# A change to a kernel

A Trainium2 kernel in raw Bass. Each change is traced through the code before it is run; then its result is given, and at the end why.

## The inputs

From the reference program:

~~~python
D_MODEL = 1024
BATCH = 1
SEQ = 256
DEPTH = 1
ATTN_HEADS = 8
HEAD_DIM = D_MODEL // 16
ATTN_WIDTH = ATTN_HEADS * HEAD_DIM
ROPE_DIM = HEAD_DIM // 4
ROPE_THETA = 500000.0
MOBA_BLOCK = 256
MOBA_TOP_K = 3
QUERY_CHUNK = 64
POOL_WINDOWS = (2, 4, 8, 16)
POOL_GROUPS = len(POOL_WINDOWS)
POOL_WIDTH = D_MODEL // 2
POOL_GROUP_DIM = POOL_WIDTH // POOL_GROUPS
N_BRANCHES = 2
IN_WIDTH = 3 * ATTN_WIDTH + POOL_WIDTH + N_BRANCHES * D_MODEL
D_FF = 2816
CONV_WIDTH = 3
EPS = 1e-6
NEG_INF = -1e30
DEPTH_2 = 2
MLA_HEADS = 8
MLA_NOPE = 64
MLA_ROPE = 32
MLA_V = 64
Q_LORA = 384
KV_LORA = 256
ROPE_BASE = 10000.0
DSA_HEADS = 8
DSA_DIM = 64
IDX_HEADS = 8
IDX_DIM = 32
TOPK_MAX = 256
D_MIX = MLA_HEADS * MLA_V + DSA_HEADS * DSA_DIM
N_EXPERTS = 16
N_GROUPS = 4
EXPERTS_PER_GROUP = N_EXPERTS // N_GROUPS
TOP_K_EXPERTS = 2
GROUP_SCORE_K = 2
D_FF_EXPERT = 512
ALPHA = (2.0 * DEPTH_2) ** 0.25
BETA = (8.0 * DEPTH_2) ** -0.25
Q_BLOCK = 128
LN_EPS = 1e-5
RMS_EPS = 1e-6
def setup_inputs(seed=0):
    out = dict(first_inputs(seed))
    for name, value in second_inputs(seed + 1).items():
        if name != "x":
            out[name + "_2"] = value
    return out
def setup_inputs(seed=0):
    import zlib
    import numpy as np
    out = dict(_drawn_inputs(seed))
    spreads = {}
    factors = {'norm_mix_g': 3.395,
     'q_norm_g': 8.0,
     'k_norm_g': 8.0,
     'norm_ffn_g': 2.992,
     'conv_b': 3.099,
     'q_norm_g_2': 8.0,
     'kv_norm_g_2': 8.0,
     'router_bias_2': 4.12}
    for name, (base, spread) in spreads.items():
        noise = np.random.default_rng([zlib.crc32(name.encode()), seed]).standard_normal(out[name].shape)
        drawn = base * np.exp(spread * noise) if base else spread * noise
        out[name] = __import__('jax').numpy.asarray(drawn.astype(out[name].dtype))
    for name, factor in factors.items():
        out[name] = (out[name] * factor).astype(out[name].dtype)
    return out
~~~

## The kernel

This version passes the check below. Parts that the changes do not touch are left out, as marked.

~~~python
from contextlib import ExitStack
import numpy as np
import concourse.bass as bass
from concourse import mybir
F32 = mybir.dt.float32
F32R = mybir.dt.float32r
BF16 = mybir.dt.bfloat16
ACT = mybir.ActivationFunctionType
ALU = mybir.AluOpType
AX = mybir.AxisListType
P = 128
SEQ, D = 256, 1024
HALVES = SEQ // P
DC = D // P
HEADS, HD = 8, 64
# ... lines 16 to 29 left out
IDX_HEADS, IDX_D = 8, 32
# ... lines 31 to 37 left out
AT_IK = AT_IQ + IDX_HEADS * IDX_D
AT_IW = AT_IK + IDX_D
# ... lines 40 to 99 left out
SEMAPHORES = """x_in0 x_in1 first_high first_in gains_in conv_in tables_in router_in ln_in out_stored
# ... lines 101 to 110 left out
 in_saved0 in_saved1 qup_saved0 qup_saved1 kv_saved0 kv_saved1 pads_zero
 kr_spread turned_a copied_q copied_k stage_zero staged turned_b copied_even copied_odd
 idx_scores idx_relu idx_added idx_masked vector_step
# ... lines 114 to 132 left out
    for half in range(HALVES):
        q = half * P + np.arange(P)
        at = half * SEQ
# ... lines 136 to 157 left out
    both = np.stack([gain, shift]).astype(np.float32)
# ... lines 159 to 161 left out
class Waits:
    def __init__(self, eng, sems):
        self.eng, self.sems, self.count = eng, sems, {}
    def next(self, name, k=1):
        self.count[name] = self.count.get(name, 0) + k
        self.eng.wait_ge(self.sems[name], self.count[name])
    def skip(self, name, k=1):
        self.count[name] = self.count.get(name, 0) + k
    def upto(self, name, n):
        if n > 0:
            self.eng.wait_ge(self.sems[name], n)
def build(nc, A, out):
    ctx = ExitStack()
    with ctx:
        def sb(name, shape, dt=F32):
            return ctx.enter_context(nc.sbuf_tensor(name, shape, dt))
        S = {name: ctx.enter_context(nc.semaphore(name)) for name in SEMAPHORES}
        bank = [ctx.enter_context(nc.psum_tensor(f"bank{i}", [P, 512], F32)) for i in range(8)]
# ... lines 180 to 208 left out
        logit = sb("logit", [P, 2, SEQ])
# ... lines 210 to 219 left out
        with nc.sbuf_tensor("hi", [P, RING, SLAB], F32R) as hi, \
                nc.sbuf_tensor("lo", [P, RING, SLAB], F32R) as lo, \
                nc.sbuf_tensor("act_r", [P, 2 * 2 * 2 * SEQ], F32R) as act_r, \
                nc.sbuf_tensor("gates", [P, 2 * DC, SEQ], F32) as gates:
# ... lines 224 to 239 left out
        before, one = marks[:, 0:P], marks[:, P:P + 1]
# ... lines 241 to 260 left out
        T_DQ, T_DK, T_IK, T_IQ = 0, 4, 6, 10
        sparse_t = gates[:, 0:12, :]
# ... lines 263 to 294 left out
            return lambda width: tile[:, n % RING, 0:k * width].rearrange("p (k n) -> p k n", k=k)
        ring_slots = [moe_w[:, RING * part + i, :] for i in (2, 0, 1) for part in range(2)]
        moe_slots = [early_w[:, i, :] for i in range(2)] + [wide_b[:]] + [raw[:, i, :] for i in range(RING)]
        moe_slots += [attention_slot[:], flat[:, 2 * FFE:2 * FFE + SLAB]] + ring_slots[0:2]
        moe_slots += [xn[:].rearrange("p a n -> p (a n)")] + ring_slots[2:]
        moe_slots += [q_t[:].rearrange("p h t -> p (h t)"), k_t[:].rearrange("p h t -> p (h t)"), wide_a[:]]
        KEYS_SLOT, RAW_SLOT, ATTENTION_SLOT, FIRST_RING, XN_SLOT, RING_SLOT, QK_SLOT, GAIN_SLOT = 2, 3, 3 + RING, 8, 10, 11, 15, 17
        LATE_SLOTS = (KEYS_SLOT, FIRST_RING, FIRST_RING + 1, QK_SLOT, QK_SLOT + 1, XN_SLOT)
        def last_in_slot(slot):
            return uses_of(slot)[-1]
        def use_in_slot(m):
            return uses_of(moe_slot(m)).index(m)
        def apart_from_ring(n):
            return n >= S_BLOCK2 and (n - S_BLOCK2) % PER_LAYER == L_O + 3
        def high(n):
            return q_r[:] if apart_from_ring(n) else hi[:, n % RING, :]
        def low(n):
            return k_r[:] if apart_from_ring(n) else lo[:, n % RING, :]
        def count(n, j=None, per=0):
            return n if j is None else j * per + n
        def layer_base(layer):
            return S_BLOCK2 + layer * PER_LAYER
        def wait_slab(eng, name, n, j=None, per=0):
            eng.wait_ge(S[name], count(n + 1, j, per))
        def wait_raw(eng, n, j=None, per=0):
            eng.wait_ge(S[f"raw_in{n % RING}"], 16 * count(n // RING + 1, j, per // RING))
        def wait_slot(eng, name, n, j=None, per=0):
            if (j is not None or n >= RING) and not apart_from_ring(n):
                eng.wait_ge(S[name], count(n - RING + 1, j, per))
        def moe_wait(eng, layer, name, n):
            eng.wait_ge(S[name], layer * MOE_COUNTS[name] + n)
        def further_rounds(eng, layer):
            eng.wait_ge(S["rounds_known"], layer + 1)
            return eng.value_load(rounds[0:1, 0:1], min_val=0, max_val=SEQ // SLOTS - 1)
        def late_experts(eng, more, earlier, body):
            with eng.If(more > 0):
                with eng.Fori(0, more) as rr:
                    if earlier is not None:
                        rr = rr + earlier
                    with eng.Fori(0, EXPERTS) as e:
                        body(e, rr * EXPERTS + e)
            return more
        def fm_bank(n, low=False):
            return bank[(0 if low else 8 - FM_BANKS) + n % FM_BANKS]
        TURN_B = (5, 2, 3, 4)
        QUP_BANKS = (4, 2)
# ... lines 341 to 346 stand in the diff
        N_STEPS = 2 * HEADS + 3
        def gate_groups_by(step):
            beside = (N_GATE - GATES_ALONE) * GATE_GROUPS - GROUPS_AHEAD - GROUPS_BEHIND
            return GATES_ALONE * GATE_GROUPS + GROUPS_AHEAD + beside * (step + 1) // N_STEPS
        def heads_of(i, part):
            at = part * SEQ
            if i < 2:
                return xs[:, 2 * i:2 * i + 2, at:at + SEQ], bank[6 + i][:].rearrange("p (c t) -> p c t", c=2)
            at += (i - 2) * P
            return xs[:, 4:8, at:at + P], bank[2 + i][:].rearrange("p (c t) -> p c t", c=4)
        def q_turned(i):
            return bank[2 - 2 * (i % 2)]
        def k_turned(i):
            return bank[3 - 2 * (i % 2)]
        def prob_bias(i, keys):
            return spare[:, (i % 4) * SEQ:(i % 4) * SEQ + keys]
        out_banks = [[bank[6], bank[7]], [bank[0], bank[1]]]
        block = ctx.enter_context(nc.Block())
        @block.sync
        def _(sp):
            def load(n, src, j=None, per=0):
                k, width = src.shape[1], src.shape[2]
                if j is not None or n >= RING:
                    sp.wait_ge(S["lo_done"], count(n - RING + 1, j, per))
                dst = raw[:, n % RING, 0:k * width].rearrange("p (k n) -> p k n", k=k)
                sp.dma_start(dst, src).then_inc(S[f"raw_in{n % RING}"], 16)
            def rows_of(w, k0, k, c0, width):
                return w[k0 * P:(k0 + k) * P, c0:c0 + width].rearrange("(k p) n -> p k n", p=P)
            w_in, w_up, w_down = A["w_in"][0], A["w_up"][0], A["w_down"][0]
            for i in range(HALVES):
                sp.dma_start(x[:, i, :], A["x"][0, i * P:(i + 1) * P, :]).then_inc(S[f"x_in{i}"], 16)
            sp.dma_start(ident, A["constants"][:, C_ID:C_MASK]).then_inc(S["first_in"], 16)
            for g in range(2):
                for i in range(4):
                    load(S_QK + 4 * g + i, rows_of(w_in, 2 * i, 2, D * g, D))
            for i in range(8):
                load(S_GATE + i, rows_of(w_in, 0, DC, 2 * D + 256 * i, 256))
            for i in range(2):
                load(S_BA + i, rows_of(A["w_branch_attn"][0], 0, 4, 512 * i, 512))
            for i in range(2):
                load(S_BP + i, rows_of(A["w_branch_pool"][0], 0, 4, 512 * i, 512))
            for i in range(4):
                load(S_OUT + i, rows_of(A["w_out"][0], 2 * i, 2, 0, D))
            up_steps = w_up.rearrange("(k p) (s j n) -> s j p k n", p=P, s=2, j=N_FF)
            down_steps = w_down.rearrange("(j k p) n -> j p k n", p=P, k=2)
            load(S_FFN, up_steps[0, 0])
# ... lines 393 to 402 left out
            for layer in range(LAYERS):
# ... lines 404 to 423 left out
                def moe_load(m, src):
# ... lines 425 to 427 left out
                    elif m == KEYS_SLOT:
# ... lines 429 to 431 left out
                    elif m < ATTENTION_SLOT:
                        sp.wait_ge(S["lo_done"], b + L_O + 2 + m - RAW_SLOT)
                    elif m < FIRST_RING:
                        sp.wait_ge(S["weighted"], 2 * HEADS * (2 * layer + 3))
                    elif m < XN_SLOT:
                        sp.wait_ge(S["slab_used"], b + L_O + 1)
                    elif m == XN_SLOT:
                        sp.wait_ge(S["heads_turned"], 4 * (layer + 1))
                    elif m < QK_SLOT:
                        sp.wait_ge(S["slab_used"], b + L_O + 2 + (m - RING_SLOT) // 2)
                    elif m < GAIN_SLOT:
                        sp.wait_ge(S["slab_used"], b + L_O + 4)
                    elif m == GAIN_SLOT:
                        return
                    elif m >= MOE_SLOTS:
# ... lines 447 to 475 left out
        def _(pool):
# ... lines 477 to 509 left out
            for layer in range(LAYERS):
# ... lines 511 to 538 left out
                for v in range(4):
                    nc.gpsimd.tensor_copy(stage[:, :, 2 + v, IDX_D * v:IDX_D * (v + 1)],
                                          proj[:, :, AT_IK:AT_IK + IDX_D]).then_inc(S["staged"], 1)
# ... lines 542 to 545 left out
                w.next("qup_saved0", 2)
                w.next("qup_saved1", 2)
# ... lines 548 to 565 left out
        def _(act):
# ... lines 567 to 626 left out
            def feature_major(chunks, gain=None, low=False, to=xs):
                for b in range(0, chunks, 2):
# ... lines 629 to 633 left out
                    else:
                        for c in range(k):
                            nc.scalar.activation(to[:, b + c, 0:SEQ], src[:, c, :], ACT.Copy,
                                                 scale=vec[:, gain(b + c):gain(b + c) + 1]).then_inc(S["fm_hi"], 1)
                    fm[0] += 1
            units = [0]
            def attention(after=None):
                base = units[0]
                def exps(i):
                    act.wait_ge(S["logits"], base + i + 1)
                    w.upto("flipped", base + i - 1)
                    keys = P * (i // HEADS + 1)
                    nc.scalar.activation(prob[:, i % 2, 0:keys], logit[:, i % 2, 0:keys], ACT.Exp,
                                         bias=row_min[:, i:i + 1], scale=-1.0,
                                         accum_out=row_sum[:, i:i + 1]).then_inc(S["probs"], 1)
                def turned(i):
                    act.wait_ge(S["flipped"], base + i + 1)
                    w.upto("weighted", base + i - 1)
# ... lines 652 to 725 left out
            for g in range(GROUPS):
                nc.scalar.activation(xs[:, 4 + g, 0:SEQ], bank[6 + g // 2][:, (g % 2) * SEQ:(g % 2 + 1) * SEQ],
                                     ACT.Copy, scale=vec[:, V_PS + g:V_PS + g + 1]).then_inc(S["mixed_hi"], 1)
# ... lines 729 to 746 left out
            def ffn_step(n, par, j, jj=None):
                first = jj is None
                split_hi(n + 2, jj, 6)
                for side in (0, 1):
                    act.wait_ge(S["slab_used"], count(n + side + 1, jj, 6))
                    if not first:
                        act.wait_ge(S["act_lo"], j)
                    for c in range(2):
                        at = j * 2 + side * FFC + c
                        nc.scalar.activation(y[:, side, c, :], bank[side][:, c * SEQ:(c + 1) * SEQ], ACT.Identity,
                                             bias=conv[:, TAPS, bass.ds(at, 1)],
                                             scale=conv[:, 2, bass.ds(at, 1)]).then_inc(S["tap2"], 1)
                    if side == 0:
                        split_hi(n + 3, jj, 6)
                act.wait_ge(S["taps_g"], j * 2 + 2)
                nc.scalar.activation(y[:, 0, :, :], y[:, 0, :, :], ACT.Silu).then_inc(S["silu_done"], 1)
                if not first:
                    split_hi(n + 4, jj, 6)
                act.wait_ge(S["act_ready"], j + 1)
                nc.scalar.copy(act_s[:, par, :, 0:SEQ], y[:, 1, :, :]).then_inc(S["act_hi"], 1)
            ffn_step(S_FFN, 0, 0)
            with act.Fori(0, (N_FF - 1) // 2) as jj:
                for s in range(2):
                    ffn_step(S_FFN_LOOP + 3 * s, (1 + s) % 2, jj * 2 + (1 + s), jj)
            split[0] = S_BLOCK2 + 1
            splits_to(S_BLOCK2 + L_IN + 1)
            earlier = None
            for layer in range(LAYERS):
                b = layer_base(layer)
                feature_major(DC)
                splits_to(b + L_IN_B + 1)
                save_half(b + L_IN + 2, "in_saved0",
                          [(proj[:, 0, IN_WIDTH * i:IN_WIDTH * (i + 1)], bank[i][:, 0:IN_WIDTH]) for i in range(2)])
                parts = [(i, at, n) for at, n in ((0, Q_LORA), (AT_KVA, KV_LORA)) for i in range(HALVES)]
                w.next("in_saved0", 2)
                for k in (0, 2, 1, 3):
                    i, at, n = parts[k]
                    if k == 1:
                        w.next("in_saved1", 2)
                    nc.scalar.activation(xn[:, i, at:at + n], proj[:, i, at:at + n], ACT.Square,
                                         accum_out=stat[:, 0, k:k + 1]).then_inc(S["squares_summed"], 1)
                w.skip("in_saved0", 1)
                w.skip("in_saved1", 1)
                splits_to(b + L_QUP + 1)
                save_half(b + L_IN_B + 1, "in_saved0", [(proj[:, 0, AT_DK:IN2], bank[6][:, 0:IN_B_WIDTH])])
                def turned_b(at):
                    act.wait_ge(S["turned_b"], 4 * layer + at + 1)
                    nc.scalar.copy(sparse_t[:, 2 * TURN_B[at]:2 * TURN_B[at] + 2, :],
                                   bank[6][:].rearrange("p (c t) -> p c t", c=2)).then_inc(S["copied_even"], 1)
# ... lines 796 to 804 stand in the diff
                                bank[QUP_BANKS[i]][:, 0:4 * MLA_D].rearrange("p (h d) -> p h d", h=4))])
                feature_major(QC + KVC, lambda c: V_QA + QC * layer + c if c < QC else V_KVA + KVC * layer + c - QC,
                              low=True, to=low_x)
                w.next("gain_sums")
                nc.scalar.copy(route[:, 4, :], bank[6][:, sums_at]).then_inc(S["copied_even"], 1)
                splits_to(b + L_UK)
                turned_b(0)
                w.next("pads_zero", 2)
                save_qup(0)
                turned_b(2)
                splits_to(b + L_UV)
                for i in range(N_IDX):
                    idx_relu(i)
                    if i >= IDX_HEADS:
                        split_quarter(b + L_DQ + (i - IDX_HEADS) // 4, i % 4)
                    if i + 1 == IDX_AFTER_QUP:
                        save_qup(1)
                    if i + 1 == IDX_AFTER_UK:
                        save_half(b + L_UK, "kv_saved0",
                                  [(k_up[:, 0, :, 0:HD], bank[0][:].rearrange("p (h d) -> p h d", h=HEADS))])
                    if i + 1 == IDX_AFTER_UV:
                        save_half(b + L_UV, "kv_saved0", [(value[:, 0, :], bank[4][:])])
                for i in range(4):
                    w.next("turned_a")
                    nc.scalar.copy(q_t[:, 2 * i:2 * i + 2, :], q_turned(i)[:].rearrange("p (c t) -> p c t", c=2))\
                        .then_inc(S["copied_q"], 1)
                    w.skip("turned_a")
                def sparse_queries(i):
                    wait_slab(act, "slab_used", b + L_DQ + i)
                    nc.scalar.copy(sparse_t[:, T_DQ + 2 * i:T_DQ + 2 * i + 2, :],
                                   bank[6 + i][:].rearrange("p (c t) -> p c t", c=2)).then_inc(S["copied_even"], 1)
                def splits_beside(i):
                    if 4 <= i < 8:
                        split_quarter(b + L_O, i - 4)
                    if i == 12:
                        sparse_queries(0)
                    if 13 <= i < 17:
                        split_quarter(b + L_O + 1, i - 13)
                attention(after=splits_beside)
                sparse_queries(1)
                def heads_high(i):
                    act.wait_ge(S["heads_turned"], 4 * layer + i + 1)
                    dst, src = heads_of(i, 0)
                    nc.scalar.copy(dst, src).then_inc(S["heads_high"], 1)
                def heads_beside(i):
                    if i in (2, 3):
                        heads_high(i - 2)
# ... lines 852 to 873 left out
                def rows_high(half):
                    act.wait_ge(S["rstd_ready"], ROOTS_EARLIER + ROOTS_PER_LAYER * layer + 2 + half)
                    w.next("ln_centred", 2)
                    for i in range(2):
                        nc.scalar.activation(row_chunks(0, half, i), x_chunks(half, i), ACT.Copy,
                                             scale=stat[:, 2, half:half + 1]).then_inc(S["rows_hi"], 1)
# ... lines 880 to 893 left out
                nc.scalar.activation(route[:, 0, :], route[:, 5, :], ACT.Exp, scale=-1.0).then_inc(S["router_exp"], 1)
# ... lines 895 to 897 left out
                def with_gains(dst, src, chunk):
                    gain, shift = (columns[:, layer, 1, g, chunk:chunk + 1] for g in range(2))
                    return nc.scalar.activation(dst, src, ACT.Identity, scale=gain, bias=shift)
# ... lines 901 to 915 left out
                def out_copied(e):
# ... lines 917 to 921 left out
                    nc.scalar.activation(expert_out[:, 0, :], from_[:], ACT.Copy, scale=slot_gate[:, e % 2:e % 2 + 1])\
# ... lines 923 to 945 left out
                def late_expert(e, t):
# ... lines 947 to 957 left out
                    nc.scalar.activation(late_out[:, 0, :], bank[2][:], ACT.Copy, scale=slot_gate[:, 0:1])\
# ... lines 959 to 965 left out
        def _(dve):
# ... lines 967 to 1018 left out
            def attention(scale, col, sparse=False, before=None, after=None, at_end=None, save_later=False):
                base = units[0]
                def logits(i):
                    half, h = divmod(i, HEADS)
                    keys = P * (half + 1)
                    m = mask[:, half, 0:keys]
                    if sparse:
                        m = prob_bias(i, keys)
                        w.upto("logits", base + i - 3)
                        nc.vector.scalar_tensor_tensor(out=m, in0=dist[:, half, 0:keys],
                                                       scalar=SLOPES[h] / scale, in1=sel_score[:, half, 0:keys],
# ... lines 1030 to 1032 left out
                    w.upto("probs", base + i - 1)
                    nc.vector.tensor_tensor_reduce(logit[:, i % 2, 0:keys], bank[i % 2][:, 0:keys], m, -scale, 3e38,
                                                   ALU.add, ALU.min, row_min[:, i:i + 1]).then_inc(S["logits"], 1)
                def save(half):
# ... lines 1037 to 1041 left out
                    tt(xn[:, half, col:col + WIDTH].rearrange("p (h d) -> p h d", h=HEADS),
# ... lines 1043 to 1350 left out
            def add_to_x(first, half, last):
                for i in range(2):
                    if half and i:
                        wait_slab(dve, "slab_used", last)
                    elif i == 0:
# ... lines 1356 to 1392 left out
                    if side == 0:
                        split_lo(n + 3, jj, 6)
                dve.wait_ge(S["silu_done"], j + 1)
                dve.wait_ge(S["taps_v"], j * 2 + 2)
                tt(y[:, 1, :, :], y[:, 0, :, :], y[:, 1, :, :], ALU.mult).then_inc(S["act_ready"], 1)
                if not first:
                    split_lo(n + 4, jj, 6)
                dve.wait_ge(S["act_hi"], j + 1)
                tt(act_s[:, par, :, SEQ:2 * SEQ], y[:, 1, :, :], act_s[:, par, :, 0:SEQ].bitcast(F32), ALU.subtract)\
                    .then_inc(S["act_lo"], 1)
            ffn_step(S_FFN, 0, 0)
            with dve.Fori(0, (N_FF - 1) // 2) as jj:
                for s in range(2):
                    ffn_step(S_FFN_LOOP + 3 * s, (1 + s) % 2, jj * 2 + (1 + s), jj)
            split[0] = S_BLOCK2 + 1
            splits_to(S_BLOCK2 + L_IN + 1)
            for i in range(HALVES):
                add_to_x(4, i, S_BLOCK2 - 1)
            earlier = None
            for layer in range(LAYERS):
                b = layer_base(layer)
                feature_major(DC)
                splits_to(b + L_IN_B + 1)
                save_half(b + L_IN + 2, "in_saved1",
                          [(proj[:, 1, IN_WIDTH * i:IN_WIDTH * (i + 1)], bank[2 + i][:, 0:IN_WIDTH]) for i in range(2)])
                mean_square([(0, 2, Q_LORA), (2, 2, KV_LORA)], EPS_RMS, 2 * HALVES)
                w.next("rstd_ready")
                for p_, (at, n) in enumerate(((0, Q_LORA), (AT_KVA, KV_LORA))):
                    for i in range(HALVES):
                        nc.vector.tensor_scalar(xn[:, i, at:at + n], proj[:, i, at:at + n],
                                                stat[:, 2, 2 * p_ + i:2 * p_ + i + 1], None, ALU.mult)\
                            .then_inc(S["normed"], 1)
                splits_to(b + L_QUP + 1)
                save_half(b + L_IN_B + 1, "in_saved1", [(proj[:, 1, AT_DK:IN2], bank[7][:, 0:IN_B_WIDTH])])
                w.next("in_saved1", 3)
                w.next("in_saved0", 3)
                nc.vector.tensor_scalar(idx_w[:], proj[:, :, AT_IW:IN2], IDX_HEADS ** -0.5, None, ALU.mult)\
                    .then_inc(S["idx_masked"], 1)
                def turned_b(at):
                    dve.wait_ge(S["turned_b"], 4 * layer + at + 1)
                    nc.vector.tensor_copy(sparse_t[:, 2 * TURN_B[at]:2 * TURN_B[at] + 2, :],
                                          bank[7][:].rearrange("p (c t) -> p c t", c=2)).then_inc(S["copied_odd"], 1)
                score = sel_score
                def idx_add(i):
                    half, h = divmod(i, IDX_HEADS)
                    keys = P * (half + 1)
                    dst = score[:, half, 0:keys]
# ... lines 1440 to 1449 stand in the diff
                    save_half(b + L_QUP + i, "qup_saved1",
                              [(q_up[:, 1, 4 * i:4 * i + 4, 0:MLA_D],
                                bank[QUP_BANKS[i] + 1][:, 0:4 * MLA_D].rearrange("p (h d) -> p h d", h=4))])
                feature_major(QC + KVC, lambda c: V_QA + QC * layer + c if c < QC else V_KVA + KVC * layer + c - QC,
                              low=True, to=low_x)
                splits_to(b + L_UK)
                turned_b(1)
                w.next("pads_zero", 2)
                save_qup(0)
                turned_b(3)
                splits_to(b + L_UV)
                w.next("idx_masked")
                def causal(half):
                    dst = score[:, half, 0:P * (half + 1)]
                    tt(dst, dst, mask[:, half, 0:P * (half + 1)], ALU.add).then_inc(S["idx_masked"], 1)
                for i in range(N_IDX):
                    idx_add(i)
                    if i == IDX_HEADS:
                        causal(0)
                    if i + 1 == IDX_AFTER_QUP:
                        save_qup(1)
                    if i + 1 == IDX_AFTER_UK:
                        save_half(b + L_UK, "kv_saved1",
                                  [(k_up[:, 1, :, 0:HD], bank[1][:].rearrange("p (h d) -> p h d", h=HEADS))])
                    if i + 1 == IDX_AFTER_UV:
                        save_half(b + L_UV, "kv_saved1", [(value[:, 1, :], bank[5][:])])
                for i in range(4):
                    w.next("turned_a", 2)
                    nc.vector.tensor_copy(k_t[:, 2 * i:2 * i + 2, :], k_turned(i)[:].rearrange("p (c t) -> p c t", c=2))\
                        .then_inc(S["copied_k"], 1)
                assert KEEP // 8 == HEADS
                def largest(i):
                    half = i // HEADS
                    if i % HEADS == 0:
                        w.next("idx_masked")
                    if i:
                        w.next("vector_step")
                    nc.vector.max(best, score[:, half, 0:P * (half + 1)]).then_inc(S["vector_step"], 1)
                def take(i):
                    dst = score[:, i // HEADS, 0:P * (i // HEADS + 1)]
                    w.next("vector_step")
                    nc.vector.match_replace(dst, best, dst, TAKEN).then_inc(S["vector_step"], 1)
                    if i == 1:
                        causal(1)
                def selection():
                    w.next("vector_step")
                    for half in range(HALVES):
                        keys = P * (half + 1)
                        dst = score[:, half, 0:keys]
                        nc.vector.tensor_scalar(dst, dst, TAKEN * 0.5, -NEG, ALU.is_le, ALU.mult).then_inc(S["vector_step"], 1)
                    w.next("vector_step", HALVES)
                    for half in range(HALVES):
                        keys = P * (half + 1)
                        dst = score[:, half, 0:keys]
                        nc.vector.scalar_tensor_tensor(out=dst, in0=dst, scalar=NEG, in1=mask[:, half, 0:keys],
# ... lines 1505 to 1519 left out
                def column_added(half, c):
                    if c == 0:
                        w.next("left_out" if half else "half_out")
                    elif half:
# ... lines 1524 to 1632 left out
        def _(pe):
            w = Waits(pe, S)
            mm = nc.tensor.matmul
# ... lines 1636 to 1638 left out
            def turn_pair(b, chunks, src, low):
                w.upto("fm_lo", fm[0] - FM_BANKS + 1)
# ... lines 1641 to 1646 left out
            def feature_major(chunks, src, ahead=DC, low=False):
# ... lines 1648 to 1651 left out
                def chunk_there(c):
                    if c % 2 == 0:
# ... lines 1654 to 1656 left out
                        w.upto("fm_lo", first + c // 2 + 1)
                return chunk_there
            def fm_ready():
                w.upto("fm_lo", fm[0])
# ... lines 1661 to 1671 left out
            def feature_major_by_half(src, there):
                first = fm[0]
                w.upto("fm_lo", first)
# ... lines 1675 to 1682 left out
                def chunk_there(c):
                    if c % 2 == 0:
                        w.upto("fm_lo", first + c // 2 + 1)
                return chunk_there
            def products(out_, lhs_hi, lhs_lo, rhs_hi, rhs_lo, first, last):
                mm(out_, lhs_hi, rhs_hi, start=first, stop=False)
                mm(out_, lhs_lo, rhs_hi, start=False, stop=False)
                return mm(out_, lhs_hi, rhs_lo, start=False, stop=last)
# ... lines 1691 to 1733 left out
            def feature_slab(n, k_chunks, columns, banks, chunk=0, j=None, per=0, ready=None):
                wait_slab(pe, "lo_done", n, j, per)
                wh, wl = (slab_of(t, n, k_chunks)(columns) for t in (hi, lo))
                for c in range(columns // P):
                    dst = banks[c // 2][:, (c % 2) * SEQ:(c % 2 + 1) * SEQ]
                    for k in range(k_chunks):
# ... lines 1740 to 1742 left out
                        col = slice(c * P, (c + 1) * P)
                        mm(dst, wh[:, k, col], x_hi, start=k == 0, stop=False)
                        mm(dst, wh[:, k, col], x_lo, start=False, stop=False)
                        ins = mm(dst, wl[:, k, col], x_hi, start=False, stop=k == k_chunks - 1)
                ins.then_inc(S["slab_used"], 1)
            units = [0]
            def attention(q, k, v, beside=None):
                base, n = units[0], 2 * HEADS
                def score(i):
# ... lines 1752 to 1754 left out
                    keys = P * (half + 1)
                    mm(bank[i % 2][:, 0:keys], q(h, half), k(h)[:, 0:keys], start=True, stop=True)\
# ... lines 1757 to 1764 left out
                def weigh(i):
                    half, h = divmod(i, HEADS)
                    pe.wait_ge(S["probs_turned"], base + i + 1)
                    for c in range(half + 1):
                        ins = mm(bank[4 + half][:, h * HD:(h + 1) * HD], prob_t[:, i % 2, c, :], v(h, c),
# ... lines 1770 to 1783 left out
            def busy(n, to):
                for _ in range(n):
                    mm(to[:], zeros[:], zeros[:, 0:1].broadcast_to([P, 512]), start=True, stop=True)
            def open_acc():
                for half in range(HALVES):
                    for i in range(2):
                        mm(acc[half][i][:], zeros[:], zeros[:, 0:1].broadcast_to([P, 512]), start=True, stop=False)
# ... lines 1791 to 1808 left out
            for g in range(GROUPS):
                dst = bank[4 + g // 2][:, (g % 2) * SEQ:(g % 2 + 1) * SEQ]
                for half in range(HALVES):
                    ins = mm(dst, vu[:, half, WIDTH + g * P:WIDTH + (g + 1) * P], band[:, g, half, :],
# ... lines 1813 to 1817 left out
            for b in range(4):
                for c in range(2):
                    for half in range(HALVES):
                        at = c * SEQ + half * P
                        col = (2 * b + c) * P
                        ins = turn(bank[(6, 7, 4, 5)[b]][:, at:at + P], qk[:, half, col:col + P])
# ... lines 1824 to 1826 left out
            def gates_to(n):
                while gate_group[0] < n:
# ... lines 1829 to 1837 left out
                    mm(dst, wh, x_hi, start=k == 0, stop=False)
                    mm(dst, wh, x_lo, start=False, stop=False)
                    ins = mm(dst, wl, x_hi, start=False, stop=k == DC - 1)
# ... lines 1841 to 1858 left out
            for g in range(GROUPS):
                ins = mm(bank[6 + g // 2][:, (g % 2) * SEQ:(g % 2 + 1) * SEQ], w_pool[:, g, :], pooled[:, g, :],
# ... lines 1861 to 1881 left out
            with pe.Fori(0, (N_FF - 1) // 2) as jj:
                for s in range(2):
                    n, j = S_FFN_LOOP + 3 * s, jj * 2 + (1 + s)
                    pe.wait_ge(S["taps_g"], j * 2)
                    feature_slab(n, DC, 256, [bank[0]], j=jj, per=6)
                    pe.wait_ge(S["taps_v"], j * 2)
                    feature_slab(n + 1, DC, 256, [bank[1]], j=jj, per=6)
                    down(n + 2, s, j, jj)
            down(S_BLOCK2 - 1, 0, N_FF, last=True)
            earlier = None
            for layer in range(LAYERS):
                b = layer_base(layer)
                if layer:
                    fm_chunk = feature_major_by_half(lambda c, half: x[:, half, c * P:(c + 1) * P],
                                                     by_columns(HALVES * (layer - 1)))
                else:
                    w.next("x_updated", 8)
                    fm_chunk = feature_major(DC, lambda c, half: x[:, half, c * P:(c + 1) * P], ahead=4)
                token_major(b + L_IN, 2, IN_CHUNKS[0], [IN_WIDTH] * 2, halves4, ready=fm_chunk, close=False)
                token_major(b + L_IN + 2, 1, IN_CHUNKS[2], [IN_WIDTH] * 2, halves4, chunk=DC - IN_CHUNKS[2], ready=fm_chunk,
                            open_=False)
                token_major(b + L_IN_B, 2, DC // 2, [IN_B_WIDTH], [[bank[6]], [bank[7]]])
                w.next("normed", 2 * HALVES)
                fm_chunk = feature_major(QC + KVC, lambda c, half: xn[:, half, c * P:(c + 1) * P], ahead=4, low=True)
                def sparse_src(c, half):
                    if c < T_IQ:
                        return stage[:, half, c - T_DK, :]
                    return proj[:, half, AT_IQ + (c - T_IQ) * P:AT_IQ + (c - T_IQ + 1) * P]
                def turn_b(at):
                    w.upto(("copied_even", "copied_odd")[at % 2], (5 * layer + 1, 2 * layer)[at % 2] + at // 2)
                    for c in range(2):
                        for half in range(HALVES):
                            col = c * SEQ + half * P
                            ins = turn(bank[6 + at % 2][:, col:col + P], sparse_src(2 * TURN_B[at] + c, half))
                    ins.then_inc(S["turned_b"], 1)
                groups, scored = [0], [0]
                def qup_first():
                    groups[0] += 1
                    if groups[0] == HALVES * QC // 2:
                        w.next("staged", 6)
                        turn_b(0)
                        turn_b(1)
                def idx_score():
                    i = scored[0]
                    scored[0] += 1
                    if i == 0:
                        w.next("copied_even", 3)
# ... lines 1929 to 1937 stand in the diff
                w.next("pads_zero", 2)
                for k in range(DC):
                    ins = mm(bank[6][:, sums_at].rearrange("p (g e) -> p g e", g=2), const[:, C_ONE:C_ONE + 1].broadcast_to([P, P]),
                             router_gb[:, :, k, :], start=k == 0, stop=k == DC - 1)
                ins.then_inc(S["gain_sums"], 1)
                qup = [[[bank[QUP_BANKS[i] + half]] for half in range(HALVES)] for i in range(2)]
                token_major(b + L_QUP, 1, QC, [4 * MLA_D], qup[0], lhs=low_x, ready=fm_chunk, between=qup_first)
                turn_b(2)
                turn_b(3)
                fm_ready()
                token_major(b + L_QUP + 1, 1, QC, [4 * MLA_D], qup[1], lhs=low_x, between=idx_score)
                token_major(b + L_UK, 1, KVC, [WIDTH], [[bank[0]], [bank[1]]], chunk=QC, lhs=low_x, between=idx_score)
                w.next("qup_saved0")
                w.next("qup_saved1")
# ... lines 1952 to 1964 stand in the diff
                        asked[0] += 1
                        n = b + L_DQ + s
                        if at == 0:
                            wait_slab(pe, "lo_done", n)
                        wh, wl = (slab_of(t, n, DC)(DQ_WIDTH)[:, k, c * P:(c + 1) * P] for t in (hi, lo))
                        ins = products(bank[6 + s][:, c * SEQ:(c + 1) * SEQ], wh, wl, xs[:, k, 0:SEQ], xs[:, k, SEQ:2 * SEQ],
                                       k == 0, k == DC - 1)
# ... lines 1972 to 1977 stand in the diff
                            for half in range(HALVES):
                                at = c * SEQ + half * P
                                ins = turn(to[:, at:at + P], src[:, half, 2 * i + c, :])
                        ins.then_inc(S["turned_a"], 1)
                    sparse_queries(GROUPS_BY_TURN[i])
                w.next("kv_saved0")
                w.next("kv_saved1")
                w.next("copied_q", 4)
                w.next("copied_k", 4)
                attention(lambda h, half: q_t[:, h, half * P:(half + 1) * P],
                          lambda h: k_t[:, h, :],
                          lambda h, c: value[:, c, h * HD:(h + 1) * HD],
                          beside=lambda i: sparse_queries(6 + 26 * i // 17 if i < 17 else 2 * 2 * DC))
                w.next("copied_even")
                def turn_x(half, c):
                    pe.wait_ge(S["ln_added"], 8 * layer + 2 * half + c + 1)
                    for k in range(4 * c, 4 * c + 4):
                        ins = turn(bank[2 + k // 2][:, SEQ * half + (k % 2) * P:SEQ * half + (k % 2 + 1) * P], x[:, half, k * P:(k + 1) * P])
                        if k % 2:
                            ins.then_inc(S["x_turned"], 1)
                def router_products(half, c):
                    for k in range(4 * c, 4 * c + 4):
                        if k % 2 == 0:
                            w.next("x_turned_odd" if k % 4 else "x_turned_even")
                        ins = mm(bank[6 + half][:, 0:EXPERTS], x_t[:, k, half * P:(half + 1) * P],
                                 router_gb[:, 0, k, :], start=k == 0, stop=k == DC - 1)
                    if c:
                        ins.then_inc(S["router_logits"], 1)
                def out_groups(half, first, end):
                    for g in range(first, end):
                        if half and g == DC + 1:
                            turn_x(0, 0)
                            turn_x(0, 1)
                        if half and g == 2 * DC - 2:
                            router_products(0, 0)
                        kk, i = divmod(g, 2)
                        if half and g >= DC:
                            i, kk = divmod(g - DC, DC // 2)
                            kk += DC // 2
                        s, k = divmod(kk, 2)
                        n = b + L_O + s
                        if half == 0 and g % 4 == 0:
                            wait_slab(pe, "lo_done", n)
                        if half == 0 and g == 0:
                            pe.wait_ge(S["heads_low"], 4 * layer + 2)
                        elif g == 8:
# ... lines 2024 to 2053 left out
                attention(lambda h, half: sparse_t[:, T_DQ + h // 2, half * P:(half + 1) * P],
                          lambda h: sparse_t[:, T_DK + h % 2, :],
# ... lines 2056 to 2071 left out
                for f in range(2):
                    mm(bank[f][:], zeros[:], zeros[:, 0:1].broadcast_to([P, 512]), start=True, stop=False)
# ... lines 2074 to 2078 left out
                mm(bank[3][:, 0:EXPERTS], before, first, start=True, stop=True)
                mm(bank[3][:, EXPERTS:2 * EXPERTS], all_ones, first, start=True, stop=False)
                mm(bank[3][:, EXPERTS:2 * EXPERTS], before, second, start=False, stop=True)
                mm(bank[3][:, 2 * EXPERTS:3 * EXPERTS], all_ones, first, start=True, stop=False)
                ins = mm(bank[3][:, 2 * EXPERTS:3 * EXPERTS], all_ones, second, start=False, stop=True)
                ins.then_inc(S["counted"], 1)
                busy(4, bank[2])
                def gather_step(g, f, to):
                    moe_wait(pe, layer, "moe_one_hot", HALVES * (g + 1))
                    for c in range(2):
                        chunk = slice((2 * f + c) * P, (2 * f + c + 1) * P)
                        for half in range(HALVES):
                            for part in range(2):
                                ins = mm(to[:, c * 256:(c + 1) * 256], x_rows[:, part, half, chunk],
# ... lines 2093 to 2098 left out
                def raise_half(to, rows_, gate, up, h):
                    for k in range(4):
                        kk = 4 * h + k
                        mm(to[0:SLOTS, :], rows_[:, kk, :], gate[:, k, :], start=kk == 0, stop=kk == DC - 1)
                        ins = mm(to[SLOTS:P, :], rows_[:, kk, :], up[:, k, :], start=kk == 0, stop=kk == DC - 1)
                    return ins
                def lower_half(act, down, h, to):
                    for k in range(2):
                        kk = 2 * h + k
                        for c in range(2):
                            ins = mm(to[SLOTS * c:SLOTS * (c + 1), :], act[:, kk, :],
# ... lines 2110 to 2120 left out
                def add_out(at, from_):
                    for half in range(HALVES):
                        for split_ in range(2):
                            for c in range(2):
                                part = slice(SLOTS * c, SLOTS * (c + 1))
                                ins = mm(acc[half][c][:], slot_to_token[part, at, half * P:(half + 1) * P],
                                         from_[part, split_, :], start=False, stop=False)
                    return ins
                def add_last(at):
                    for half in range(HALVES):
                        for split_ in range(2):
                            for c in range(2):
                                part = slice(SLOTS * c, SLOTS * (c + 1))
                                ins = mm(acc[half][c][:], slot_to_token[part, at, half * P:(half + 1) * P],
# ... lines 2135 to 2169 left out
                def gather_parts(f, pairs, stop=False):
                    for c in range(2):
                        chunk = slice((2 * f + c) * P, (2 * f + c + 1) * P)
                        for half, part in pairs:
                            ins = mm(bank[f][:, c * 256:(c + 1) * 256], x_rows[:, part, half, chunk], one_hot[:, 0, half],
# ... lines 2175 to 2206 left out
                def late_expert(e, t):
                    pe.wait_ge(S["late_hot"], t * HALVES + HALVES)
                    for c in range(DC):
                        for half in range(HALVES):
                            for part in range(2):
                                ins = mm(bank[2][:, c * SLOTS:(c + 1) * SLOTS], x_rows[:, part, half, c * P:(c + 1) * P],
# ... lines 2213 to 2223 left out
                    for c in range(4):
                        ins = mm(bank[3][:, c * SLOTS:(c + 1) * SLOTS], act_chunk(act_e, c), ident[SLOTS:P, SLOTS:P],
# ... lines 2226 to 2238 left out
                for which in range(2):
                    for c in range(2):
                        mm(gain_banks[which][c][:], const[32 * which:32 * which + 1, C_ONE:C_ONE + 1].broadcast_to([1, P]),
# ... lines 2242 to 2260 left out
~~~

## The check

Each version is built for the chip and then run in the instruction-level simulator with its race detector on. The run must end, and the outputs must be finite and agree with the reference within bounds. A version can fail by a data race, a semaphore race, a deadlock, NaN or inf, wrong values, a read of memory that it has not written, or a refusal by the build. The simulator fills memory that was never written with NaN and refuses most reads of bytes that still belong to an earlier tile.

## Change 1, to the kernel above

~~~diff
--- before.py
+++ after.py
@@ -341,6 +341,9 @@
         IDX_AFTER_QUP, IDX_AFTER_UK, IDX_AFTER_UV = 6, 10, 14
         N_IDX = HALVES * IDX_HEADS
         GROUPS_BY_TURN = (0, 0, 3, 6)
+        IDX_BANKS = (6, 7) * (N_IDX // 2 - 2) + (2, 3, 6, 7)
+        def idx_at(i, keys):
+            return bank[IDX_BANKS[i]][:, 0:keys]
         N_GATE, GATE_GROUPS = 8, 2 * DC
         GATES_ALONE = 2
         GROUPS_AHEAD, GROUPS_BEHIND, GROUPS_LAST = 10, 10, 6
@@ -796,9 +799,8 @@
                 def idx_relu(i):
                     keys = P * (i // IDX_HEADS + 1)
                     act.wait_ge(S["idx_scores"], N_IDX * layer + i + 1)
-                    w.upto("idx_added", N_IDX * layer + i - 1)
-                    nc.scalar.activation(logit[:, i % 2, 0:keys], bank[6 + i % 2][:, 0:keys], ACT.Relu,
-                                         scale=IDX_D ** -0.5).then_inc(S["idx_relu"], 1)
+                    at = idx_at(i, keys)
+                    nc.scalar.activation(at, at, ACT.Relu, scale=IDX_D ** -0.5).then_inc(S["idx_relu"], 1)
                 def save_qup(i):
                     save_half(b + L_QUP + i, "qup_saved0",
                               [(q_up[:, 0, 4 * i:4 * i + 4, 0:MLA_D],
@@ -1440,10 +1442,10 @@
                     w.next("idx_relu")
                     weight = idx_w[:, half, h:h + 1]
                     if h == 0:
-                        nc.vector.tensor_scalar(dst, logit[:, i % 2, 0:keys], weight, None, ALU.mult)\
+                        nc.vector.tensor_scalar(dst, idx_at(i, keys), weight, None, ALU.mult)\
                             .then_inc(S["idx_added"], 1)
                     else:
-                        nc.vector.scalar_tensor_tensor(out=dst, in0=logit[:, i % 2, 0:keys], scalar=weight, in1=dst,
+                        nc.vector.scalar_tensor_tensor(out=dst, in0=idx_at(i, keys), scalar=weight, in1=dst,
                                                        op0=ALU.mult, op1=ALU.add).then_inc(S["idx_added"], 1)
                     w.next("idx_added")
                 def save_qup(i):
@@ -1929,9 +1931,12 @@
                         w.next("copied_odd", 2)
                     half, h = divmod(i, IDX_HEADS)
                     keys = P * (half + 1)
-                    if i >= 2:
-                        pe.wait_ge(S["idx_relu"], N_IDX * layer + i - 1)
-                    mm(bank[6 + i % 2][:, 0:keys], sparse_t[:, T_IQ + h // 4, half * P:(half + 1) * P],
+                    if IDX_BANKS[i] in IDX_BANKS[:i]:
+                        w.upto("idx_added", N_IDX * layer + i - IDX_BANKS[:i][::-1].index(IDX_BANKS[i]))
+                    elif i >= 2:
+                        w.upto("qup_saved0", 2 * (layer + 1))
+                        w.upto("qup_saved1", 2 * (layer + 1))
+                    mm(idx_at(i, keys), sparse_t[:, T_IQ + h // 4, half * P:(half + 1) * P],
                        sparse_t[:, T_IK + h % 4, 0:keys], start=True, stop=True).then_inc(S["idx_scores"], 1)
                 w.next("in_saved0", 3)
                 w.next("in_saved1", 3)
@@ -1952,13 +1957,14 @@
                 token_major(b + L_UV, 1, KVC, [WIDTH], [[bank[4]], [bank[5]]], chunk=QC, lhs=low_x, between=idx_score)
                 while scored[0] < N_IDX:
                     idx_score()
-                for name in ("qup_saved0", "qup_saved1", "kv_saved0", "kv_saved1"):
+                for name in ("kv_saved0", "kv_saved1"):
                     w.next(name)
                 pe.wait_ge(S["rope_summed"], 2 + 4 * (layer + 1))
                 w.next("kr_spread")
-                w.next("idx_relu", N_IDX)
                 asked = [0]
                 def sparse_queries(groups_by):
+                    if groups_by and not asked[0]:
+                        w.upto("idx_added", N_IDX * (layer + 1))
                     while asked[0] < groups_by:
                         s, at = divmod(asked[0], 2 * DC)
                         c, k = divmod(at, DC)
@@ -1972,6 +1978,8 @@
                         if at == 2 * DC - 1:
                             ins.then_inc(S["slab_used"], 1)
                 for i in range(4):
+                    if i == 0:
+                        w.upto("idx_added", N_IDX * (layer + 1) - 2)
                     for src, to, copied in ((q_up, q_turned(i), "copied_q"), (k_up, k_turned(i), "copied_k")):
                         w.upto(copied, 4 * layer + i - 1 if i else 0)
                         for c in range(2):
~~~

### Trace

1. Hunks in order.
 - Build scope: adds `IDX_BANKS` and `idx_at`. `(6, 7) * (N_IDX // 2 - 2)` with N_IDX = 16 gives twelve entries, then 2, 3, 6, 7: units 0 to 11 alternate banks 6 and 7, 12 is bank 2, 13 bank 3, 14 bank 6, 15 bank 7.
 - ACT `idx_relu`: works in place in PSUM, drops `w.upto("idx_added", ...)`, no longer writes `logit`.
 - DVE `idx_add`: reads the PSUM bank instead of `logit`.
 - PE `idx_score`: waits on `idx_added`, or on `qup_saved0/1` at a bank's late first use, instead of `idx_relu`.
 - PE after the scores: drops the second `next` on `qup_saved0/1` and `w.next("idx_relu", N_IDX)`. `sparse_queries` gains a wait for all `idx_added`.
 - PE turn loop: at i == 0 waits for `idx_added` of 16(layer+1)-2.

2. Operand rules. `nc.scalar.activation(at, at, ACT.Relu, ...)` reads and writes F32 in one bank over identical elements, and ScalarE may write 4-byte dtypes to PSUM. The DVE `scalar_tensor_tensor` has `in0` in PSUM, `in1=dst` in `sel_score` and a [P,1] scalar from `idx_w`, both SBUF. The Trainium skill's PSUM page allows VectorE one tensor input from PSUM, and there is one. Widths are 128 or 256 fp32, inside one 512-column bank.

3. Does the new PE wait name the right unit? The value is i minus the index of the bank in the reversed prefix.
 - i=2: prefix reversed (7,6), index of 6 is 1, wait 1, so add(0) is done, the last user of bank 6.
 - i=3: reversed (6,7,6), index of 7 is 1, wait 2, add(1) done.
 - i=9: wait 8, add(7), bank 7.
 - i=14: reversed starts 3,2,7,6; index 3, wait 11, add(10), bank 6.
 - i=15: reversed starts 6,3,2,7; index 3, wait 12, add(11), bank 7.
 Layer 1 adds 16. Each add follows `w.next("idx_relu")` on DVE, so ACT's access is finished too.

4. With ACT's `w.upto("idx_added", ...)` gone, can relu(i) overwrite data that DVE still reads? relu(i) waits for `idx_scores` of i+1, and that matmul was issued only after the add of the bank's previous unit. relu(i+1) works in another bank than add(i): 6 against 7, 2 against 7, 3 against 2, 6 against 3. No two engines share a bank at once.

5. First uses of banks 2 and 3 at i=12 and 13. `elif i >= 2` waits for `qup_saved0` and `qup_saved1` of 2(layer+1). Their last readers are `save_qup(1)`: ACT from bank 2, DVE from bank 3, since `QUP_BANKS = (4, 2)`. Each save increments once per list item, as the old two single `next` calls per layer agree. The wait reaches 2 in layer 0 and 4 in layer 1, covering both saves. L_UV writes banks 4 and 5 and L_UK banks 0 and 1, so neither touches 2 or 3.

6. The removed `next` changes the count kept in `Waits`. PE's remaining `w.next("qup_saved0")` before L_UV asks for 1 in layer 0. In layer 1 it asks for 2, where the old code asked for 3; `upto` does not move the count. Value 2 is already met by layer 0. L_UV overwrites banks 4 and 5, which `save_qup(0)` reads: is that a race in layer 1?
 The constants 6, 10, 14 place six scores beside L_QUP+1, four beside L_UK and four beside L_UV. The `token_major` body is left out, but these match 6 and 4 groups. So scores 0 to 9 come before this wait, and score 9 in layer 1 waits for `idx_added` of 24, the adds 0 to 7.
 On DVE, `save_qup(0)` precedes idx_add(0). On ACT, `save_qup(0)` precedes idx_relu(0), and DVE's adds wait for those relus. The Trainium skill's PSUM page calls the ScalarE and VectorE queues strict FIFO, and engine-attached increments fire at completion. A later instruction on such an engine reports after the earlier save. The chain save, relu, add, PE wait orders the reads of banks 4 and 5 before L_UV. The stale wait is redundant in layer 1 rather than the sole guard.

7. Correction to the weight of step 6: FIFO does not make same-engine read-after-write visible without a wait, as the VectorE page warns. That hazard concerns a following instruction that starts early. Here the question is whether an older read is over once several younger instructions have signalled; DVE also waits for its own `idx_added` after every add. Eight adds lie between, so the reads are long over. Only a checker that ignored in-order completion would object.

8. `q_up` reads by the turns formerly followed the second `qup_saved` wait. PE program order puts score 12's wait for 2(layer+1) earlier, so both saves are complete in both layers. `rope_summed`, `kr_spread`, and the `kv_saved` waits remain.

9. Turns into banks 2 and 3 at i=0: q_turned(0) is bank 2, k_turned(0) bank 3. The wait of 16(layer+1)-2 is 14 or 30, so adds 12 and 13 are finished. At i=1 banks 0 and 1 are free after `kv_saved0/1`. At i=2 banks 2 and 3 follow the copies by `upto(copied, ...)`.

10. Sparse queries use banks 6 and 7. `GROUPS_BY_TURN` is 0, 0, 3, 6; the calls with 0 issue nothing. At 3, `asked[0]` is 0, so PE waits for 16 or 32 and then writes. Later calls have asked > 0, and the first wait covers both banks.

11. Deadlock? Score 8 needs add(6), behind DVE's `save_qup(1)`, which needs L_QUP+1 used: issued before L_UK. Score 12 needs both `save_qup(1)`, placed after unit 5. Score 14 needs add(10), behind the L_UK save: that slab is already issued. The turn wait of 14 needs add(13), before the L_UV save. ACT's L_DQ quarters start at unit 8 and need a ring slot three slabs back (L_QUP+1), and L_DQ+1 at unit 12 needs L_UK. No cycle.

12. `logit` loses its index-score use; DVE still writes it and ACT reads it in attention under `logits` and `probs`. `idx_relu` and `idx_added` still increment 16 per layer, so DVE's counters hold. Values remain fp32, same arithmetic.

13. Weighing: every changed bank reuse has an ordering. The riskiest new access is the layer 1 write of banks 4 and 5 behind a wait that is met early; `w.upto("idx_added", N_IDX * layer + i - ...)` at score 9 closes it through engine order. The residual risk is how strictly the race check treats that chain. The forecast is a pass.

Verdict before the run: it passes the check (chance of passing: 85 in 100).

### Result

The version passed the check.

## Why change 1 passed

A near version failed with a data race:

~~~text
PsumBankConflict: PSUM bank conflict (core 0): Activation READ(bank6) and the earlier PE WRITE(bank6) both use PSUM bank 6, partitions 0-31, and nothing orders them: the earlier instruction is PE instruction #2566 and engine Activation is only synchronized with PE instructions through #2558.
Prior Instruction I-6611 :  PE Matmult out=[dt.float32@bank6_set+256:[[512, 128], [1, 128]]] in=[dt.float32@gates_set+2048:[[4096, 128], [1, 128]], dt.float32@gates_set+2560:[[4096, 128], [1, 128]]] start_tensor_calc=True stop_tensor_calc=True tile_size=(128, 128) tile_position=(0, 0)  update:S[idx_scores]++1
[cut]
~~~

From that version to this one:

~~~diff
--- before.py
+++ after.py
@@ -342,8 +342,7 @@
         N_IDX = HALVES * IDX_HEADS
         GROUPS_BY_TURN = (0, 0, 3, 6)
-        IDX_RING = 4
+        IDX_BANKS = (6, 7) * (N_IDX // 2 - 2) + (2, 3, 6, 7)
         def idx_at(i, keys):
-            col = (i % IDX_RING // 2) * SEQ
-            return bank[6 + i % 2][:, col:col + keys]
+            return bank[IDX_BANKS[i]][:, 0:keys]
         N_GATE, GATE_GROUPS = 8, 2 * DC
         GATES_ALONE = 2
@@ -1933,6 +1932,9 @@
                     half, h = divmod(i, IDX_HEADS)
                     keys = P * (half + 1)
-                    if i >= IDX_RING:
-                        pe.wait_ge(S["idx_added"], N_IDX * layer + i + 1 - IDX_RING)
+                    if IDX_BANKS[i] in IDX_BANKS[:i]:
+                        w.upto("idx_added", N_IDX * layer + i - IDX_BANKS[:i][::-1].index(IDX_BANKS[i]))
+                    elif i >= 2:
+                        w.upto("qup_saved0", 2 * (layer + 1))
+                        w.upto("qup_saved1", 2 * (layer + 1))
                     mm(idx_at(i, keys), sparse_t[:, T_IQ + h // 4, half * P:(half + 1) * P],
                        sparse_t[:, T_IK + h % 4, 0:keys], start=True, stop=True).then_inc(S["idx_scores"], 1)
@@ -1956,5 +1958,5 @@
                 while scored[0] < N_IDX:
                     idx_score()
-                for name in ("qup_saved0", "qup_saved1", "kv_saved0", "kv_saved1"):
+                for name in ("kv_saved0", "kv_saved1"):
                     w.next(name)
                 pe.wait_ge(S["rope_summed"], 2 + 4 * (layer + 1))
@@ -1977,4 +1979,6 @@
                             ins.then_inc(S["slab_used"], 1)
                 for i in range(4):
+                    if i == 0:
+                        w.upto("idx_added", N_IDX * (layer + 1) - 2)
                     for src, to, copied in ((q_up, q_turned(i), "copied_q"), (k_up, k_turned(i), "copied_k")):
                         w.upto(copied, 4 * layer + i - 1 if i else 0)
~~~

The delicate place is a PE score matmul reusing a PSUM bank that ACT's in-place Relu or DVE's add still uses. `w.upto("idx_added", N_IDX * layer + i - IDX_BANKS[:i][::-1].index(IDX_BANKS[i]))` holds the matmul until the bank's last unit has been added: count 1 for i=2, 11 for i=14, plus 16 in layer 1. That add itself follows the Relu.

The near version kept four units in two banks, split by `col = (i % IDX_RING // 2) * SEQ`, and waited only `if i >= IDX_RING`, for `i + 1 - IDX_RING`. Its message names the PE write at `bank6_set+256`. The operands `gates_set+2048` and `gates_set+2560` are chunks 8 and 10, that is `T_IK + 2` and `T_IQ`, so this is unit 2. It had no `idx_added` wait at all. The ACT read of bank 6 is not printed in full; likely it is the Relu of unit 0, in columns 0 to 127.

The columns are disjoint, yet the pair conflicts. The deciding rule stands in the Trainium skill's PSUM page and in the message alike: two engines must be ordered by bank and 32-partition quadrant, not by address. Now i=2 waits for the first add. The first units in banks 2 and 3 wait for both `qup_saved` counts of 2(layer+1).

On a chip. No chip run of this version is shown, and a pass in the simulator leaves that open.

The trace in hindsight. The forecast was right. Steps 3 and 4 decided it: the wait values recount as 1, 2, 8, 11 and 12 for i=2, 3, 9, 14 and 15, and neighbouring units always sit in different banks. Step 13 named the layer 1 write of banks 4 and 5 as the riskiest access, while the near version broke at the reuse of bank 6, which step 3 had closed. Step 6 rests on the left-out `token_major` body for how many scores precede the L_UV wait. The pass settles the doubt of steps 7 and 13 for the simulator's race check only: it accepts that `w.next("qup_saved0")` asks for just 2 in layer 1.

To carry over. When scores of several units share PSUM banks between PE, ACT and DVE, check for each matmul that the last reader of the whole bank is awaited, including the first reuse. Disjoint columns of one bank do not protect two engines from each other.
